# A change to a kernel

A Trainium2 kernel in Tile. Each change is traced through the code before it is run; then its result is given, and at the end why.

## The inputs

From the reference program:

~~~python
D_MODEL = 2048
BATCH = 1
SEQ = 256
DEPTH = 1
CHUNK = 64
Q_BLOCK = 128
EPS = 1e-6
MLA_HEADS = 8
MLA_Q_RANK = 512
MLA_KV_RANK = 512
MLA_NOPE = 128
MLA_ROPE = 64
MLA_V = 128
ROPE_THETA = 10000.0
MLA_WIDTH = MLA_HEADS * MLA_V
GLA_HEADS = 4
GLA_DK = 128
GLA_DV = 256
GLA_GATE_RANK = 16
GLA_GATE_NORMALIZER = 16.0
GLA_KEY = GLA_HEADS * GLA_DK
GLA_VAL = GLA_HEADS * GLA_DV
D_FF = 5632
N_MOD = 9
IN_SPLITS = (MLA_Q_RANK, MLA_KV_RANK, MLA_ROPE,
             GLA_KEY, GLA_KEY, GLA_VAL,
             GLA_GATE_RANK, GLA_VAL,
             D_MODEL, D_MODEL)
D_IN = sum(IN_SPLITS)
kernel_name = 'hybrid_mla_gla_macaron_adaln'
~~~

The reference program's inputs, by name, type and shape:

~~~text
x: float32 [1, 256, 2048]
c: float32 [1, 2048]
positions: int32 [1, 256]
w_ada: float32 [1, 2048, 18432]
b_ada: float32 [1, 18432]
g_ffn1: float32 [1, 2048]
w1_a: float32 [1, 2048, 5632]
w3_a: float32 [1, 2048, 5632]
w2_a: float32 [1, 5632, 2048]
g_mix: float32 [1, 2048]
w_in: float32 [1, 2048, 8272]
g_q_lat: float32 [1, 512]
w_uq: float32 [1, 512, 1536]
g_qn: float32 [1, 128]
g_qr: float32 [1, 64]
g_kv_lat: float32 [1, 512]
w_ukv: float32 [1, 512, 2048]
g_kn: float32 [1, 128]
g_kr: float32 [1, 64]
w_gk_up: float32 [1, 16, 512]
b_gk: float32 [1, 512]
g_gla: float32 [1, 256]
w_proj_a: float32 [1, 1024, 2048]
w_proj_b: float32 [1, 1024, 2048]
w_out: float32 [1, 2048, 2048]
g_ffn2: float32 [1, 2048]
w1_b: float32 [1, 2048, 5632]
w3_b: float32 [1, 2048, 5632]
w2_b: float32 [1, 5632, 2048]
g_final: float32 [1, 2048]
~~~

## The kernel

This version passes the check below. Parts that the changes do not touch are left out, as marked.

~~~python
import math
from contextlib import ExitStack, nullcontext
import numpy as np
import concourse.bass as bass
import concourse.tile as tile
from concourse import mybir
from concourse._compat import with_exitstack
F32 = mybir.dt.float32
F32R = mybir.dt.float32r
I32 = mybir.dt.int32
AF = mybir.ActivationFunctionType
ALU = mybir.AluOpType
AX = mybir.AxisListType
PSUM = bass.MemoryType.PSUM
P = 128
D = 2048
S = 256
TB = 2
KT = D // P
DFF = 5632
NC_FF = DFF // 512
H = 8
EPS = 1e-6
NEG = -3.0e38
MAGIC = 1.5 * 2.0 ** 23
INV2PI = [float.fromhex(v) for v in
# ... lines 27 to 32 stand in the diff
    PE, ACT, DVE, POOL, SP = nc.tensor, nc.scalar, nc.vector, nc.gpsimd, nc.sync
    const = ctx.enter_context(tc.tile_pool(name="const", bufs=1))
    wk = ctx.enter_context(tc.tile_pool(name="wk", bufs=2, reuse_waits="tile"))
    raws = ctx.enter_context(tc.tile_pool(name="raws", bufs=3, reuse_waits="tile"))
    hl = ctx.enter_context(tc.tile_pool(name="hl", bufs=6, reuse_waits="tile"))
    hTp = ctx.enter_context(tc.tile_pool(name="hTp", bufs=1, reuse_waits="tile"))
    psA = ctx.enter_context(tc.tile_pool(name="psA", bufs=2, space=PSUM, reuse_waits="tile"))
    psB = ctx.enter_context(tc.tile_pool(name="psB", bufs=4, space=PSUM, reuse_waits="tile"))
    def bank(name):
        return psB.tile([P, 512], F32, tag="bank", name=name)
    def acc_tile(name):
        return psA.tile([P, TB, 512], F32, tag="acc", name=name)
    def wkA(name):
        return wk.tile([P, 1024], F32, tag="wA", name=name)
# ... lines 47 to 55 stand in the diff
    rows = const.tile([P, 160], F32, name="rows")
    posi = const.tile([P, TB], I32, name="posi")
    ab = [const.tile([P, 2 * KT], F32, name=f"ab{i}") for i in range(3)]
    def rstd_of(dst, ss, n, width):
        t = wk.tile([P, 16], F32, tag="st", name="var", bufs=4)
        DVE.tensor_scalar(t[:, :width], ss, scalar1=1.0 / n, scalar2=EPS, op0=ALU.mult, op1=ALU.add)
        POOL.tensor_tensor(dst, t[:, :width], mhalf[:, :width], op=ALU.pow)
    def load_unit(ap, width=2048, pool=None):
        raw = pool() if pool else raws.tile([P, 2048], F32, tag="raw", name="raw")
        SP.dma_start(raw[:, :width], ap)
        return raw
    last_cast = [None]
    def split_raw(raw, src_cols, n):
        res = []
        per = max(1, (src_cols // n) // 2)
        k = 0
        while k * n < src_cols:
            w = min(per * n, src_cols - k * n)
            wh = hl.tile([P, 1024], F32R, tag="wh", name="wh")
            wl = hl.tile([P, 1024], F32R, tag="wl", name="wl")
            src = raw[:, k * n:k * n + w]
            last_cast[0] = ACT.copy(wh[:, :w], src)
            DVE.tensor_tensor(wl[:, :w], src, wh[:, :w].bitcast(F32), op=ALU.subtract)
            for q in range(w // n):
                res.append((wh[:, q * n:(q + 1) * n], wl[:, q * n:(q + 1) * n]))
            k += w // n
        return res
    def unit_parts(ap, nkt, n):
        return split_raw(load_unit(ap, nkt * n), nkt * n, n)
    def mm3(out, xh, xl, wh, wl, start, stop):
        PE.matmul(out, xh, wh, start=start, stop=False)
        PE.matmul(out, xh, wl, start=False, stop=False)
        PE.matmul(out, xl, wh, start=False, stop=stop)
    rate = [0.0, 0.0]
    def gemm(acc, units, n=512, tbm=None, mid=None, hook=None):
        total = sum(u[1] for u in units)
        tbm = tbm or (0, 0)
        i = 0
        held = []
        def run(tb, parts, i, xs, k0):
            for j, (wh, wl) in enumerate(parts):
                xh, xl = xs(k0 + j, tb)
                out = acc[tb][:, :n] if isinstance(acc, list) else acc[:, tb, :n]
                mm3(out, xh, xl, wh, wl, start=(i + j == 0), stop=(i + j == total - 1))
        for ui, (ap, nkt, k0, xs) in enumerate(units):
            if hook and ui in hook:
                hook[ui]()
            parts = unit_parts(ap, nkt, n)
            if tbm[0] <= ui < tbm[1]:
                held.append((parts, i, xs, k0))
                run(0, *held[-1])
                if ui == tbm[1] - 1:
                    if mid:
                        mid()
                    for h in held:
                        run(1, *h)
            else:
                for j, part in enumerate(parts):
                    if hook and j > 0 and ui + j / nkt in hook:
                        hook[ui + j / nkt]()
                    for tb in range(TB):
                        run(tb, [part], i + j, xs, k0 + j)
            i += nkt
            rate[1] += rate[0]
            while rate[1] >= 1.0:
                fill(1)
                rate[1] -= 1.0
        if hook and len(units) in hook:
            hook[len(units)]()
    ada_q = []
    ada_done = set()
    def ada_unit(c_bc, j, kt, pool=None):
        ada_done.add((j, kt))
        raw = load_unit(a["w_ada"][j, kt], pool=pool)
        dst = mod[:, j * 16 + kt:j * 16 + kt + 1]
        DVE.scalar_tensor_tensor(out=raw, in0=raw, scalar=1.0, in1=c_bc, op0=ALU.mult,
                                 op1=ALU.mult, accum_out=dst)
    def fill(k):
        while k > 0 and ada_q:
            ada_q.pop(0)()
            k -= 1
    def need(j, kt):
        while (j, kt) not in ada_done:
            fill(1)
# ... lines 140 to 166 stand in the diff
        need(3 * i, hi - 1)
        need(3 * i + 1, hi - 1)
        t = wk.tile([P, 16], F32, tag="st", name="modt", bufs=4)
        w = hi - lo
        DVE.tensor_tensor(ab[i][:, KT + lo:KT + hi], mod[:, sh + lo:sh + hi],
                          cols[:, C_BADA + sh + lo:C_BADA + sh + hi], op=ALU.add)
        DVE.tensor_tensor(t[:, :w], mod[:, sc + lo:sc + hi],
                          cols[:, C_BADA + sc + lo:C_BADA + sc + hi], op=ALU.add)
        DVE.scalar_tensor_tensor(out=ab[i][:, lo:hi], in0=t[:, :w], scalar=1.0,
                                 in1=cols[:, c_g + lo:c_g + hi], op0=ALU.add, op1=ALU.mult)
    def gate_rows(pool, i, scale, name):
        j = 3 * i + 2
        g = pool.tile([P, D], F32, tag="ring", name=name)
        have = set()
        def cols_of(kg):
            if kg not in have:
                have.add(kg)
                need(j, kg * 4 + 3)
                col = wk.tile([P, 16], F32, tag="st", name="gcol", bufs=4)
                k0 = j * 16 + kg * 4
                DVE.tensor_tensor(col[:, 0:4], mod[:, k0:k0 + 4],
                                  cols[:, C_BADA + k0:C_BADA + k0 + 4], op=ALU.add)
                if scale != 1.0:
                    DVE.tensor_scalar(col[:, 0:4], col[:, 0:4], scalar1=scale, scalar2=None, op0=ALU.mult)
                ps = bank("gate_ps")
                PE.transpose(ps[:4, :P], col[:, 0:4], ident)
                row = wk.tile([4, P], F32, tag="grow", name="gate_row", bufs=1)
                ACT.copy(row, ps[:4, :P])
                dst = a["scratch"][i, kg * 512:(kg + 1) * 512]
                POOL.dma_start(dst.rearrange("(k n) -> k n", k=4), row)
                POOL.dma_start(g[:, kg * 512:(kg + 1) * 512],
                               dst.rearrange("(o n) -> o n", o=1).to_broadcast([P, 512]))
            return g[:, kg * 512:(kg + 1) * 512]
        return cols_of
    ss_t = const.tile([P, TB, 4], F32, name="ss_t")
    rs_t = const.tile([P, TB], F32, name="rs_t")
    def sumsq_chunk(tb, n, eng=ACT):
        j = wkA("junk")
        xv, acc = x_sb[:, tb, n * 512:(n + 1) * 512], ss_t[:, tb, n:n + 1]
        if eng is ACT:
            ACT.activation(j[:, :512], xv, AF.Square, accum_out=acc)
        else:
            DVE.scalar_tensor_tensor(out=j[:, :512], in0=xv, scalar=1.0, in1=xv, op0=ALU.mult,
                                     op1=ALU.mult, accum_out=acc)
    def finish_rstd(tb):
        t = wk.tile([P, 16], F32, tag="st", name="ssum", bufs=4)
        DVE.tensor_reduce(t[:, 0:1], ss_t[:, tb, 0:3], axis=AX.X, op=ALU.add)
        DVE.tensor_scalar(t[:, 1:2], t[:, 0:1], scalar1=1.0 / D, scalar2=EPS, op0=ALU.mult, op1=ALU.add)
        DVE.tensor_scalar(t[:, 2:3], ss_t[:, tb, 3:4], scalar1=1.0 / D, scalar2=t[:, 1:2],
                          op0=ALU.mult, op1=ALU.add)
        POOL.tensor_tensor(rs_t[:, tb:tb + 1], t[:, 2:3], mhalf[:, 0:1], op=ALU.pow)
    def new_hT_tb(tb):
        return (hTp.tile([P, KT, P], F32R, tag=f"hTh{tb}", name="hTh"),
                hTp.tile([P, KT, P], F32R, tag=f"hTl{tb}", name="hTl"))
    def next_hT(i):
        hT = []
        def then(tb):
            hT.append(new_hT_tb(tb))
            for kg in range(4):
                with tc.high_priority() if kg == 0 else nullcontext():
                    norm_T(hT, i, tb, kg * 4, 4)
        return hT, then
    def new_hT():
        return [new_hT_tb(tb) for tb in range(TB)]
    def xs_of(hT):
# ... lines 232 to 244 stand in the diff
        hf = wkB("hf")
        for k in range(nk):
            kt = k0 + k
            o, s_ = hf[:, k * P:(k + 1) * P], ps[:, k * P:(k + 1) * P]
            if k % 2 == 0 and not early:
                DVE.tensor_scalar(o, s_, scalar1=ab[i][:, kt:kt + 1],
                                  scalar2=ab[i][:, KT + kt:KT + kt + 1], op0=ALU.mult, op1=ALU.add)
            else:
                ACT.activation(o, s_, AF.Identity, scale=ab[i][:, kt:kt + 1],
                               bias=ab[i][:, KT + kt:KT + kt + 1])
        hi = hT[tb][0][:, k0:k0 + nk, :]
        lo = hT[tb][1][:, k0:k0 + nk, :]
        hv = hf[:, :w].rearrange("p (k t) -> p k t", k=nk)
        ACT.copy(hi, hv)
        DVE.tensor_tensor(lo, hv, hi.bitcast(F32), op=ALU.subtract)
    def ffn_act(acc1, acc3):
        s = wkA("silu")
        sv = s.rearrange("p (t n) -> p t n", t=TB)
        ACT.activation(sv, acc1, AF.Silu)
        g = wkB("gact")
        DVE.tensor_tensor(g.rearrange("p (t n) -> p t n", t=TB), acc3, sv, op=ALU.mult)
        return g
    def ffn_gT(g, ring, name):
        gT = ring.tile([P, 2, 4, S], F32R, tag="ring", name=name)
        for kk in range(2):
            ps = bank("gT_ps")
            for k in range(2):
                for tb in range(TB):
                    c0 = tb * 512 + (kk * 2 + k) * P
                    PE.transpose(ps[:, k * S + tb * P:k * S + (tb + 1) * P], g[:, c0:c0 + P], ident)
            pv = ps.rearrange("p (k t) -> p k t", k=2)
            hi = gT[:, 0, kk * 2:kk * 2 + 2, :]
            ACT.copy(hi, pv)
            DVE.tensor_tensor(gT[:, 1, kk * 2:kk * 2 + 2, :], pv, hi.bitcast(F32), op=ALU.subtract)
        return gT
    def resid(acc, g, n, tbs, tail=False, then=None):
        with tc.high_priority() if tail and n == 3 else nullcontext():
            resid_ops(acc, g, n, tbs, tail)
# ... lines 283 to 285 left out
    def resid_ops(acc, g, n, tbs, tail):
        nt = len(tbs)
        t = wkA("res")
        tv = t[:, :nt * 512].rearrange("p (t n) -> p t n", t=nt)
        av = acc[tbs[0]].unsqueeze(1) if nt == 1 else acc
        DVE.tensor_tensor(tv, av, g(n).unsqueeze(1).broadcast_to([P, nt, 512]), op=ALU.mult)
        xv = x_sb[:, tbs[0]:tbs[0] + nt, n * 512:(n + 1) * 512]
        DVE.tensor_tensor(xv, xv, tv, op=ALU.add)
        for tb in tbs if tail else ():
            sumsq_chunk(tb, n)
            if n == 3:
                finish_rstd(tb)
    def add_product(units, g, n, tail, then, tbm, hook=None):
        g(n)
        if tail and n == 3:
            y = [bank("y0"), bank("y1")]
            gemm(y, units, tbm=tbm, mid=lambda: resid(y, g, n, [0], True, then))
            resid(y, g, n, [1], True, then)
        else:
            y = acc_tile("y")
            gemm(y, units, hook=hook)
            resid(y, g, n, [0, 1], tail)
    def ffn_down(w2, chunks, gTs, flush, g, tail, after=None, then=None):
        def xs_g(i):
            return lambda k, tb: (gTs[i][:, 0, k, tb * P:(tb + 1) * P],
                                  gTs[i][:, 1, k, tb * P:(tb + 1) * P])
        for n in range(4):
            add_product([(w2[c, n], 4, 0, xs_g(i)) for i, c in enumerate(chunks)], g, n, tail, then,
                        (len(chunks) - 3, len(chunks)), hook={2: flush} if n == 0 else None)
            if after:
                after(n)
    def up_units(w, c, xs):
        return [(w[kg, c], 4, kg * 4, xs) for kg in range(4)]
    def ffn_up(w1, w3, chunks, ring, xs, first=False):
        gTs, late = [], []
        def flush():
            while late:
                gTs.append(ffn_gT(late.pop(0), ring, "gT"))
        for c in chunks:
            a1 = acc_tile("a1")
            gemm(a1, up_units(w1, c, xs), tbm=(0, 3) if first and c == chunks[0] else None)
            flush()
            a3 = acc_tile("a3")
# ... lines 329 to 422 stand in the diff
        def low_tiles():
            while lows:
                k0, n, hf = lows.pop(0)
# ... lines 426 to 527 stand in the diff
            ACT.dma_start(rows[:, 0:128], a["rows"][:, 0:128].to_broadcast([P, 128]))
            ACT.dma_start(rows[:, 128:160], a["freq"].to_broadcast([P, 32]))
        rate[0] = RATE
        g_row = gate_rows(f1r, 0, 0.5, "ga1")
        ffn_down(a["w2_a"], list(range(NPRO)), gTs, lambda: gTs.append(ffn_gT(g_of.pop(NPRO - 1), f1r, "gT")), g_row, False)
        chunks = range(NPRO, NC_FF)
        gTs, flush = ffn_up(a["w1_a"], a["w3_a"], chunks, f1r, xs)
        mod_cols(1, 0, 16, C_GMX)
        hT, then = next_hT(1)
        ffn_down(a["w2_a"], list(chunks), gTs, flush, g_row, True, after=lambda n: fill(1000 if n == 2 else 0),
                 then=then)
        rate[0] = 0.0
    xs = xs_of(hT)
    def parts_T(dst_hi, dst_lo, src):
        ACT.copy(dst_hi, src)
        DVE.tensor_tensor(dst_lo, src, dst_hi.bitcast(F32), op=ALU.subtract)
    def v3(t, n=512):
        return t.rearrange("p (t n) -> p t n", t=TB)[:, :, :n]
    win = a["w_in"]
    def in_units(i):
        return [(win[kg, i], 4, kg * 4, xs) for kg in range(4)]
    I_KV, I_GA, I_GO, I_H, I_GB = 0, 1, 5, 7, 11
    with tc.tile_pool(name="mx", bufs=1, reuse_waits="tile") as mx:
# ... lines 551 to 553 left out
        with tc.tile_pool(name="mla", bufs=1, reuse_waits="tile") as ml:
            posf = ml.tile([P, TB], F32, name="posf")
            DVE.tensor_copy(posf, posi)
            scr = wkA("scr")
            part = lambda i: scr[:, i * 64:(i + 1) * 64]
            ang = part(0)
# ... lines 560 to 564 left out
            a2 = part(1)
            DVE.tensor_tensor(a2, ang, a1r.bitcast(F32), op=ALU.subtract)
            turn, tx, tr = part(2), part(3), part(4)
            def frac(dst, src):
                DVE.tensor_scalar(tr, src, scalar1=MAGIC, scalar2=None, op0=ALU.add)
                DVE.tensor_scalar(tr, tr, scalar1=-MAGIC, scalar2=None, op0=ALU.add)
                DVE.tensor_tensor(dst, src, tr, op=ALU.subtract)
# ... lines 572 to 574 left out
            for i, (src, j) in enumerate(terms):
# ... lines 576 to 580 left out
                else:
                    DVE.tensor_tensor(turn, turn, tx, op=ALU.add)
            frac(turn, turn)
            tbv = lambda t: t.rearrange("p (t f) -> p t f", t=TB)
            sn, cs, nsn = tbv(part(5)), tbv(part(6)), tbv(part(7))
            def sin_of(dst):
# ... lines 587 to 589 left out
                ACT.activation(dst.rearrange("p t f -> p (t f)"), tx, AF.Sin)
            sin_of(sn)
            DVE.tensor_scalar(turn, turn, scalar1=0.25, scalar2=None, op0=ALU.add)
# ... lines 593 to 595 left out
            scale = 192.0 ** -0.5
            gq = part(8)
            DVE.tensor_scalar(gq, rows[:, 0:64], scalar1=scale, scalar2=None, op0=ALU.mult)
            tabs = []
            for g in (gq, rows[:, 64:128]):
# ... lines 601 to 608 left out
                tabs.append((ta, tb_))
            gqk = ml.tile([P, 1], F32, name="gqk")
            DVE.scalar_tensor_tensor(out=gqk, in0=cols[:, C_GQN:C_GQN + 1], scalar=scale,
                                     in1=cols[:, C_GKN:C_GKN + 1], op0=ALU.mult, op1=ALU.mult)
            def latent(parts, c_g, name):
                junk = wkA("junk")
                ss = wk.tile([P, 16], F32, tag="st", name="lss", bufs=4)
                rs = ml.tile([P, TB], F32, tag="lrs", name="lrs", bufs=2)
# ... lines 617 to 629 left out
                def finish():
                    for kk in range(2):
# ... lines 632 to 638 left out
                        for k in range(2):
                            kt = kk * 2 + k
# ... lines 641 to 646 left out
            acc = acc_tile("lat")
# ... lines 648 to 650 left out
            for u in range(8):
                if u == 2:
                    kv_done()
                for j, (wh, wl) in enumerate(unit_parts(a["w_qc"][u], 2, 592)):
                    k = u * 2 + j
                    for tb in range(TB):
                        xh, xl = xs(k, tb)
# ... lines 658 to 672 left out
            kss = wk.tile([P, 16], F32, tag="st", name="kss", bufs=4)
# ... lines 674 to 694 left out
            def gate_a(n, hook):
                acc = acc_tile("ga")
# ... lines 697 to 699 left out
            def mla_pair(hp, k_hook):
# ... lines 701 to 708 left out
                kss = wk.tile([P, 16], F32, tag="st", name="kss", bufs=4)
                DVE.tensor_reduce(kss[:, 0:4], sk[:, :512].rearrange("p (g d) -> p g d", g=4),
                                  axis=AX.X, op=ALU.add)
# ... lines 712 to 721 left out
                st = {}
                def queries(hook):
# ... lines 724 to 728 left out
                    qss = wk.tile([P, 16], F32, tag="st", name="qss", bufs=4)
                    for tb in range(TB):
                        DVE.tensor_reduce(qss[:, tb * 2:tb * 2 + 2],
                                          sqv[:, tb, 0:256].rearrange("p (h d) -> p h d", h=2),
                                          axis=AX.X, op=ALU.add)
                        DVE.tensor_reduce(qss[:, 4 + tb * 2:6 + tb * 2],
                                          sqv[:, tb, 256:384].rearrange("p (h d) -> p h d", h=2),
                                          axis=AX.X, op=ALU.add)
# ... lines 737 to 757 left out
                def keys_T():
                    st["k"] = ml.tile([P, 2, S], F32, tag="kT", name="kT")
                    ACT.copy(flat(st["k"]), tr("kT_ps", kn, P))
                def queries_T():
                    st["q"] = ml.tile([P, 2, S], F32, tag="qT", name="qT")
# ... lines 763 to 776 left out
                        mxs = wk.tile([P, 16], F32, tag="st", name="mxs", bufs=4)
# ... lines 778 to 808 left out
            for hp in range(1, 4):
                parts = mla_pair(hp, {0: probs_T, 1: outputs})
# ... lines 811 to 816 left out
        for n in range(4):
            acc = acc_tile("pa")
# ... lines 819 to 822 left out
        with tc.tile_pool(name="late", bufs=1, reuse_waits="tile") as lt, ExitStack() as ctx2:
            c_bc = load_c(lt)
# ... lines 825 to 828 left out
            with tc.tile_pool(name="gla", bufs=1, reuse_waits="tile") as gl:
# ... lines 830 to 864 left out
                def gla_head(h, hook):
# ... lines 866 to 891 left out
                    st = gl.tile([P, 3, 256], F32, tag="st3", name="st3")
# ... lines 893 to 928 left out
                        gss = wk.tile([P, 16], F32, tag="st", name="gss", bufs=4)
# ... lines 930 to 956 left out
                def gate_b(n, hook=None):
                    acc = acc_tile("gb")
# ... lines 959 to 962 left out
                def proj_b(n, sb):
                    acc = acc_tile("pb")
# ... lines 965 to 975 left out
            def merge_T(kg):
                for tb in range(TB):
                    ps = bank("mT_ps")
                    for k in range(4):
                        PE.transpose(ps[:, k * P:(k + 1) * P],
                                     m_sb[:, tb, (kg * 4 + k) * P:(kg * 4 + k + 1) * P], ident)
                    parts_T(mT[tb][0][:, kg * 4:kg * 4 + 4, :], mT[tb][1][:, kg * 4:kg * 4 + 4, :],
# ... lines 983 to 988 left out
            lt2 = ctx2.enter_context(tc.tile_pool(name="late2", bufs=1, reuse_waits="tile"))
            g_row = gate_rows(lt2, 1, 1.0, "ga2")
            hT, then = next_hT(2)
            for n in range(4):
                if n == 3:
                    fill(1000)
                    mod_cols(2, 0, 16, C_GF2)
                add_product([(a["w_out"][kg, n], 4, kg * 4, xs_of(mT)) for kg in range(4)],
                            g_row, n, True, then, (1, 4), hook={1: lambda: merge_T(3)} if n == 0 else None)
            rate[0] = 0.0
    with tc.tile_pool(name="f2", bufs=1, reuse_waits="tile") as f2, \
            tc.tile_pool(name="f2r", bufs=7, reuse_waits="tile") as f2r:
        xs = xs_of(hT)
        c_bc = load_c(f2)
        q_ada(c_bc, 8)
        rate[0], rate[1] = 0.5, -4.0
        gTs, flush = ffn_up(a["w1_b"], a["w3_b"], range(6), f2r, xs, True)
        fill(1000)
        g_row = gate_rows(f2r, 2, 0.5, "ga3")
        ffn_down(a["w2_b"], list(range(6)), gTs, flush, g_row, False)
        chunks = range(6, NC_FF)
        gTs, flush = ffn_up(a["w1_b"], a["w3_b"], chunks, f2r, xs)
        gfin = f2.tile([P, D], F32, tag="cbc", name="gfin")
        ACT.dma_start(gfin, a["g_final"].to_broadcast([P, D]))
        def scale_g(n):
            if n < 3:
                for tb in range(TB):
                    xv = x_sb[:, tb, n * 512:(n + 1) * 512]
                    DVE.tensor_tensor(xv, xv, gfin[:, n * 512:(n + 1) * 512], op=ALU.mult)
        def finish(tb):
            r = rs_t[:, tb:tb + 1]
            part = lambda n: x_sb[:, tb, n * 512:(n + 1) * 512]
            DVE.scalar_tensor_tensor(out=part(3), in0=part(3), scalar=r, in1=gfin[:, 1536:2048],
                                     op0=ALU.mult, op1=ALU.mult)
            SP.dma_start(a["out"][tb, :, 1536:2048], part(3))
            ACT.mul(part(0), part(0), r)
            ACT.dma_start(a["out"][tb, :, 0:512], part(0))
            DVE.tensor_scalar(part(2), part(2), scalar1=r, scalar2=None, op0=ALU.mult)
            SP.dma_start(a["out"][tb, :, 1024:1536], part(2))
            ACT.mul(part(1), part(1), r)
            ACT.dma_start(a["out"][tb, :, 512:1024], part(1))
        ffn_down(a["w2_b"], list(chunks), gTs, flush, g_row, True, after=scale_g, then=finish)
def _units(w):
    K, N = w.shape
    return np.ascontiguousarray(
        w.reshape(K // 512, 4, 128, N // 512, 512).transpose(0, 3, 2, 1, 4)
    ).reshape(K // 512, N // 512, 128, 2048)
def _cols(v):
    return v.reshape(-1, 128).T
def _layout(i):
    f = {k: np.asarray(v) for k, v in i.items()}
    r = {"x": f["x"].reshape(TB, P, D), "c": f["c"].reshape(1, D)}
    r["pos"] = f["positions"].reshape(TB, P).T
    r["w_ada"] = f["w_ada"][0].T.reshape(9, KT, P, D)
    cols = np.concatenate([_cols(f[k][0]) for k in (
        "b_ada", "g_ffn1", "g_mix", "g_ffn2", "g_q_lat", "g_kv_lat", "g_qn", "g_kn")], axis=1)
    r["rows"] = np.concatenate([f[k][0] for k in ("g_qr", "g_kr", "g_gla")]).reshape(1, 384)
    r["g_final"] = f["g_final"].reshape(1, D)
    for k in ("w1_a", "w3_a", "w2_a", "w1_b", "w3_b", "w2_b", "w_proj_a", "w_proj_b", "w_out"):
        r[k] = _units(f[k][0])
    w = f["w_in"][0]
    q, kv, kr, gq, gk, gv, glr, go, ga, gb = np.split(
        w, np.cumsum([512, 512, 64, 512, 512, 1024, 16, 1024, 2048]), axis=1)
    heads = [p for h in range(4) for p in (gq[:, h * 128:(h + 1) * 128], gk[:, h * 128:(h + 1) * 128],
                                           gv[:, h * 256:(h + 1) * 256])]
    r["w_in"] = _units(np.concatenate([kv, ga, go] + heads + [gb], axis=1))
    qc = np.concatenate([q[:, :256], kr, q[:, 256:], glr], axis=1)
    r["w_qc"] = qc.reshape(8, 2, P, 592).transpose(0, 2, 1, 3).reshape(8, P, 1184)
    u = f["w_uq"][0].reshape(4, P, 4, 2, 192)
    u = np.concatenate([u[..., :128].reshape(4, P, 4, 256), u[..., 128:].reshape(4, P, 4, 128)], axis=-1)
    r["w_uq"] = u.transpose(2, 1, 0, 3).reshape(4, P, 4 * 384)
    r["w_ukv"] = f["w_ukv"][0].reshape(4, P, 4, 512).transpose(2, 1, 0, 3).reshape(4, P, 2048)
    r["w_gk"] = np.concatenate([f["w_gk_up"][0], f["b_gk"].reshape(1, 512)], axis=0)
    t = np.arange(P)
    same = (t[:, None] // 64) == (t[None, :] // 64)
# ... lines 1064 to 1071 stand in the diff
    import concourse.bacc as bacc
    from concourse.bass_utils import run_bass_kernel_spmd
    arrays = _layout(inputs)
    nc = bacc.Bacc("TRN2", target_bir_lowering=False, num_devices=1)
    aps = {k: nc.dram_tensor(f"in_{k}", v.shape, mybir.dt.from_np(v.dtype), kind="ExternalInput").ap()
           for k, v in arrays.items()}
    aps["out"] = nc.dram_tensor("out", (TB, P, D), F32, kind="ExternalOutput").ap()
    aps["scratch"] = nc.dram_tensor("scratch", (3, D), F32).ap()
    with tile.TileContext(nc) as tc:
        layer_kernel(tc, aps)
    r = run_bass_kernel_spmd(nc, [{f"in_{k}": v for k, v in arrays.items()}], core_ids=[0])
    return r.results[0]["out"].reshape(1, S, D)
~~~

## The check

Each version is built for the chip and then run in the instruction-level simulator with its race detector on. The run must end, and the outputs must be finite and agree with the reference within bounds. A version can fail by a data race, a semaphore race, a deadlock, NaN or inf, wrong values, a read of memory that it has not written, or a refusal by the build. The simulator fills memory that was never written with NaN and refuses most reads of bytes that still belong to an earlier tile. Tile gives a tile its slot at its first write; tiles of one tag take their slots in the order in which the code first writes them, while other ready work may be reordered; a deadlock over slots is found when the kernel is built. The race detector takes semaphore waits and drains, with what follows from them, as order. Queue order serves between TensorE's matmuls and transposes, except in the row-tile case below; on another engine it does not order a compute instruction's write after an earlier compute instruction's read, whatever the distance. It also counts as data races, when nothing orders them, two engines on one PSUM bank and 32-partition quadrant, reads included; two matmuls from different row tiles of one tiling mode into one bank and quadrant; and two Pool instructions in which different Q7 cores both read or both write the same 16 partitions, the cores being counted from each operand's start partition. A wait on an engine's compute instruction covers its earlier compute instructions. Most reads of SBUF or PSUM bytes last written under another tensor's name are refused, padding included.

## Change 1, to the kernel above

~~~diff
--- before.py
+++ after.py
@@ -27,6 +27,21 @@
           ("0x1.46p-3", "-0x1.9f2p-16", "-0x1.1b2p-30", "0x1.106p-44", "-0x1.6bp-57")]
 C_BADA, C_GF1, C_GMX, C_GF2, C_GQL, C_GKV, C_GQN, C_GKN = 0, 144, 160, 176, 192, 196, 200, 201
 R_GQR, R_GKR, R_GGLA, R_FREQ = 0, 64, 128, 384
+NPRO = 6
+GROUPS = (1, 5, 10)
+STARTS = [sum(GROUPS[:g]) for g in range(len(GROUPS))]
+EVERY = [(c, wi) for c in range(NPRO) for wi in range(2)]
+FRONT = [[], EVERY[-4:], EVERY[:4]]
+def opening_order():
+    slots = []
+    for gi, (k0, nk) in enumerate(zip(STARTS, GROUPS)):
+        by_row = nk - 2 if gi == len(GROUPS) - 1 else nk
+        last = FRONT[gi + 1] if gi + 1 < len(GROUPS) else []
+        slots += [(gi, *e, k0 + k) for k in range(by_row) for e in FRONT[gi]]
+        slots += [(gi, *e, k0 + k) for e in FRONT[gi] for k in range(by_row, nk)]
+        slots += [(gi, *e, k0 + k) for e in EVERY if e not in FRONT[gi] + last for k in range(nk)]
+        slots += [(gi, *e, k0 + k) for e in last for k in range(nk)]
+    return [slots[q:q + 4] for q in range(0, len(slots), 4)]
 @with_exitstack
 def layer_kernel(ctx: ExitStack, tc: tile.TileContext, a: dict):
     nc = tc.nc
@@ -47,9 +62,9 @@
     def wkB(name):
         return wk.tile([P, 1024], F32, tag="wB", name=name)
     x_sb = const.tile([P, TB, D], F32, name="x_sb")
-    small = const.tile([P, 588], F32, name="small")
-    cols, ident, tri, strict, ind = (small[:, 0:202], small[:, 202:330], small[:, 330:458],
-                                     small[:, 458:586], small[:, 586:588])
+    small = const.tile([P, 604], F32, name="small")
+    cT, ident, cols, tri, strict, ind = (small[:, 0:16], small[:, 16:144], small[:, 144:346], small[:, 346:474],
+                                         small[:, 474:602], small[:, 602:604])
     mhalf = const.tile([P, 16], F32, name="mhalf")
     POOL.memset(mhalf, -0.5)
     mod = const.tile([P, 144], F32, name="mod")
@@ -140,27 +155,32 @@
     def q_ada(c_bc, j):
         for kt in range(KT):
             ada_q.append(lambda kt=kt: ada_unit(c_bc, j, kt))
-    WARM = 16
     warm = []
+    pacc = []
+    def keep_warm(n):
+        for _ in range(n):
+            tc.keep_in_program_order(PE.matmul(warm[0], warm[1], warm[1], start=True, stop=True))
     def load_c(pool, first=False):
         c_bc = pool.tile([P, D], F32, tag="cbc", name="c_bc")
         if not first:
             ACT.dma_start(c_bc, a["c"].to_broadcast([P, D]))
             ACT.activation(c_bc, c_bc, AF.Silu)
             return c_bc
-        SP.dma_start(c_bc[0:1, :], a["c"])
+        SP.dma_start(small[:, 0:144], a["small"][:, 0:144])
         ones = wkA("ones")[:, :P]
         POOL.memset(ones, 1.0)
+        warm.extend([pacc[0][:, 0, 0:P], ones])
         ACT.activation(mod[:, 0:16], mhalf, AF.Silu)
-        ACT.activation(c_bc[0:1, :], c_bc[0:1, :], AF.Silu)
+        sT = wk.tile([P, 16], F32, tag="st", name="silu_c", bufs=4)
+        ACT.activation(sT, cT, AF.Silu)
+        keep_warm(6)
         for kg in range(4):
             ps = bank("c_ps")
-            PE.matmul(ps, ones[0:1, :], c_bc[0:1, kg * 512:(kg + 1) * 512], start=True, stop=True)
+            for k in range(4):
+                tc.keep_in_program_order(
+                    PE.transpose(ps[:, k * P:(k + 1) * P], sT[:, kg * 4 + k:kg * 4 + k + 1].broadcast_to([P, P]), ident))
             ACT.copy(c_bc[:, kg * 512:(kg + 1) * 512], ps)
-        ps = bank("warm")
-        for _ in range(WARM):
-            PE.matmul(ps[:, 0:P], ones, ones, start=True, stop=True)
-        warm.extend([ps, ones])
+        keep_warm(12)
         return c_bc
     def mod_cols(i, lo, hi, c_g):
         sh, sc = 3 * i * 16, (3 * i + 1) * 16
@@ -232,13 +252,15 @@
         return lambda k, tb: (hT[tb][0][:, k, :], hT[tb][1][:, k, :])
     def norm_T(hT, i, tb, k0, nk):
         mod_T(hT, i, tb, k0, nk, xn_T(tb, k0, nk))
-    def xn_T(tb, k0, nk):
+    def xn_T(tb, k0, nk, in_order=False):
         w = nk * P
         xn = wkA("xn")
         ACT.mul(xn[:, :w], x_sb[:, tb, k0 * P:k0 * P + w], rs_t[:, tb:tb + 1])
         ps = bank("xT")
         for k in range(nk):
-            PE.transpose(ps[:, k * P:(k + 1) * P], xn[:, k * P:(k + 1) * P], ident)
+            t = PE.transpose(ps[:, k * P:(k + 1) * P], xn[:, k * P:(k + 1) * P], ident)
+            if in_order:
+                tc.keep_in_program_order(t)
         return ps
     def mod_T(hT, i, tb, k0, nk, ps, early=False):
         w = nk * P
@@ -329,94 +351,72 @@
             gemm(a3, up_units(w3, c, xs))
             late.append(ffn_act(a1, a3))
         return gTs, flush
-    NPRO = 6
-    GROUPS = (3, 6, 7)
-    FRONT = ((0, 0), (0, 1), (1, 0))
     ADA_END = 5
     RATE = 0.75
     with tc.tile_pool(name="f1", bufs=1, reuse_waits="tile") as f1, \
             tc.tile_pool(name="f1r", bufs=7, reuse_waits="tile") as f1r:
+        raws_of = opening_order()
+        last_group = len(GROUPS) - 1
+        late, gTs, todo, g_of, silu_of, sums = [], [], [], {}, {}, {}
+        n_raw = [0]
+        def ramp_raw():
+            n_raw[0] += 1
+            n = n_raw[0]
+            ring = (n % 5 in (2, 4) if n < 10 else n % 4 == 0) and not late and not gTs
+            return (f1r.tile([P, 2048], F32, tag="ring", name="raw") if ring else
+                    raws.tile([P, 2048], F32, tag="raw", name="raw"))
+        pacc.extend([acc_tile("pacc"), acc_tile("pacc")])
         c_bc = load_c(f1, True)
-        for tb in range(TB):
-            for hf in range(2):
-                SP.dma_start(x_sb[:, tb, hf * 1024:(hf + 1) * 1024],
-                             a["x"][tb, :, hf * 1024:(hf + 1) * 1024])
-        SP.dma_start(small, a["small"])
-        for tb in range(TB):
-            for n in range(4):
-                sumsq_chunk(tb, n, DVE)
-            finish_rstd(tb)
-        hT = new_hT()
-        xs = xs_of(hT)
-        sums = []
-        gTs = []
-        starts = [sum(GROUPS[:g]) for g in range(len(GROUPS))]
-        raws_of, first_use = [], {}
-        for gi, nk in enumerate(GROUPS):
-            cw = [(c, wi) for c in range(NPRO) for wi in range(2) if (c, wi) not in FRONT]
-            step = 1 if gi == 0 else 2
-            slots = [(gi, c, wi, k) for q in range(0, nk, step) for c, wi in FRONT
-                     for k in range(q, min(q + step, nk))]
-            slots += [(gi, c, wi, k) for c, wi in cw for k in range(nk)]
-            per = len(FRONT) if gi == 0 else 4
-            head = len(FRONT) * nk
-            groups = [slots[q:min(q + per, head)] for q in range(0, head, per)]
-            groups += [slots[q:q + 4] for q in range(head, len(slots), 4)]
-            for grp in groups:
-                for _, c, wi, k in grp:
-                    first_use.setdefault(starts[gi] + k, len(raws_of))
-                raws_of.append(grp)
-        before = [sum(len(g) for g in raws_of[:r]) for r in range(len(raws_of) + 1)]
         for kt in range(KT):
             for j in (1, 0):
-                ada_q.append(lambda kt=kt, j=j: ada_unit(
-                    c_bc, j, kt, lambda: ramp_raw(f1r if kt < GROUPS[0] else None)))
+                ada_q.append(lambda kt=kt, j=j: ada_unit(c_bc, j, kt, ramp_raw))
         n_ada = len(ada_q)
         for j in (2, 3, 4, 5):
             q_ada(c_bc, j)
         n_all = len(ada_q)
-        marks = [(before[first_use[k]], 2 * (k + 1)) for k in range(GROUPS[0])]
-        for gi in range(1, len(GROUPS)):
-            k = starts[gi] + GROUPS[gi] - 1
-            marks.append((before[first_use[k]], 2 * (k + 1)))
-        marks.append((before[-1], n_ada + ADA_END))
+        fill(1)
+        for tb in range(TB):
+            SP.dma_start(x_sb[:, tb, :], a["x"][tb])
+        fill(1)
+        SP.dma_start(small[:, 144:604], a["small"][:, 144:604])
+        hT = new_hT()
+        xs = xs_of(hT)
+        early = (2, 3, 5, 6, 7, 9, 10, 12)
+        marks = [(len(early) - 1, early[-1]), (27, n_ada), (len(raws_of), n_ada + ADA_END)]
         def target(r):
-            b = before[r]
-            for (b0, n0), (b1, n1) in zip(marks, marks[1:]):
-                if b <= b1:
-                    return n0 + (n1 - n0) * (b - b0) / max(1, b1 - b0)
-            return marks[-1][1]
-        xnT = {}
-        blocks = []
-        for k0, nk in zip(starts, GROUPS):
-            blocks += [(k0, nk)] if nk <= 4 else [(k0 + q, min(2, nk - q)) for q in range(0, nk, 2)]
-        edges = [k0 + nk for k0, nk in blocks]
-        cast = [None]
-        hfs = {}
-        def issue_xT(upto):
-            while blocks and blocks[0][0] <= upto:
-                k0, nk = blocks.pop(0)
-                with tc.issue_after(cast[0].ins) if cast[0] else nullcontext():
-                    ps = [xn_T(tb, k0, nk) for tb in range(TB)]
-                for k in range(nk):
-                    xnT[k0 + k] = [p[:, k * P:(k + 1) * P] for p in ps]
-        lows = []
-        hdone = [0]
+            if r < len(early):
+                return early[r]
+            for (r0, n0), (r1, n1) in zip(marks, marks[1:]):
+                if r <= r1:
+                    return n0 + (n1 - n0) * (r - r0) // (r1 - r0)
+        xnT, hfs, lows = {}, {}, []
+        h_rows = [(k, 1) for k in range(6)] + [(k, 2) for k in range(6, KT, 2)]
+        def x_block(tb, k0):
+            ps = xn_T(tb, k0, 4, True)
+            for k in range(4):
+                xnT[k0 + k, tb] = ps[:, k * P:(k + 1) * P]
+            return ps
+        def keep_x(tb, k0, ps):
+            ACT.copy(x_sb[:, tb, k0 * P:(k0 + 4) * P], ps)
+            for k in range(4):
+                xnT.pop((k0 + k, tb))
         def h_tiles():
-            while True:
-                k0 = hdone[0]
-                n = 1 if k0 < GROUPS[0] else next((b1 - k0 for b1 in edges if b1 > k0), 1)
-                if k0 >= KT or any((j, k) not in ada_done for j in range(2) for k in range(k0, k0 + n)):
+            while h_rows:
+                k0, n = h_rows[0]
+                if any((j, k) not in ada_done for j in range(2) for k in range(k0, k0 + n)):
                     return
-                hdone[0] += n
+                h_rows.pop(0)
                 mod_cols(0, k0, k0 + n, C_GF1)
-                issue_xT(k0)
                 hf = wkB("hf")[:, :TB * n * P].rearrange("p (t k n) -> p t k n", t=TB, k=n)
-                for tb in range(TB):
-                    for k in range(n):
-                        ACT.activation(hf[:, tb, k], xnT[k0 + k][tb], AF.Identity,
-                                       scale=ab[0][:, k0 + k:k0 + k + 1],
-                                       bias=ab[0][:, KT + k0 + k:KT + k0 + k + 1])
+                for k in range(n):
+                    scale, bias = ab[0][:, k0 + k:k0 + k + 1], ab[0][:, KT + k0 + k:KT + k0 + k + 1]
+                    if (k0 + k, 0) in xnT:
+                        for tb in range(TB):
+                            ACT.activation(hf[:, tb, k], xnT[k0 + k, tb], AF.Identity, scale=scale, bias=bias)
+                    else:
+                        ACT.activation(hf[:, :, k], x_sb[:, :, (k0 + k) * P:(k0 + k + 1) * P], AF.Identity,
+                                       scale=scale, bias=bias)
+                for tb in range(TB):
                     ACT.copy(hT[tb][0][:, k0:k0 + n, :], hf[:, tb])
                 lows.append((k0, n, hf))
                 hfs[k0] = hf
@@ -426,102 +426,100 @@
                 for tb in range(TB):
                     DVE.tensor_tensor(hT[tb][1][:, k0:k0 + n, :], hf[:, tb],
                                       hT[tb][0][:, k0:k0 + n, :].bitcast(F32), op=ALU.subtract)
-        parts = {}
-        late = []
-        front = {}
-        n_raw = [0]
-        issue_xT(0)
-        for _ in range(WARM // 2):
-            tc.keep_in_program_order(PE.matmul(warm[0][:, 0:P], warm[1], warm[1], start=True, stop=True))
-        def ramp_raw(pool):
-            if pool is None:
-                n_raw[0] += 1
-                pool = f1r if n_raw[0] % 4 == 0 and not late and not gTs else raws
-            return (f1r.tile([P, 2048], F32, tag="ring", name="raw") if pool is f1r else
-                    raws.tile([P, 2048], F32, tag="raw", name="raw"))
-        def evacuate(r, gi, c, wi, acc):
-            if gi == 0 and wi == 0:
-                sums.append(f1r.tile([P, 2, TB, 512], F32, tag="ring", name=f"sum{c}"))
-            if gi == 0:
-                if isinstance(acc, list):
-                    for tb in range(TB):
-                        ACT.copy(sums[c][:, wi, tb], acc[tb])
+        def pieces(e):
+            acc = pacc[slot_of[e]]
+            if isinstance(acc, list):
+                return [(acc[tb].unsqueeze(1), slice(tb, tb + 1)) for tb in range(TB)]
+            return [(acc, slice(0, TB))]
+        def add_up(e):
+            c, wi = e
+            if c not in sums:
+                sums[c] = [f1r.tile([P, 2, TB, 512], F32, tag="ring", name=f"sum{c}"), set()]
+            dst, have = sums[c]
+            for p, ts in pieces(e):
+                if wi in have:
+                    DVE.tensor_tensor(dst[:, wi, ts], p, dst[:, wi, ts], op=ALU.add)
                 else:
-                    ACT.copy(sums[c][:, wi], acc)
+                    ACT.copy(dst[:, wi, ts], p)
+            have.add(wi)
+        def silu(c):
+            silu_of[c] = wkA("silu")
+            ACT.activation(silu_of[c], sums[c][0][:, 0].rearrange("p t n -> p (t n)"), AF.Silu)
+        def glu(c):
+            g_of[c] = wkB("gact")
+            DVE.tensor_tensor(g_of[c], sums[c][0][:, 1].rearrange("p t n -> p (t n)"), silu_of.pop(c), op=ALU.mult)
+        def finished(r, gi, e):
+            if gi < last_group and e in FRONT[gi + 1] and e in FRONT_OPEN:
                 return
-            if isinstance(acc, list):
-                for tb in range(TB):
-                    DVE.tensor_tensor(sums[c][:, wi, tb], acc[tb], sums[c][:, wi, tb], op=ALU.add)
-            else:
-                DVE.tensor_tensor(sums[c][:, wi], acc, sums[c][:, wi], op=ALU.add)
-            if gi == len(GROUPS) - 1:
-                todo.append((r + 1, lambda: silu(c) if wi == 0 else glu(c)))
-                if wi == 1:
+            add_up(e)
+            free_slots.append(slot_of.pop(e))
+            if gi == last_group:
+                c, wi = e
+                todo.append((r + 1, lambda: glu(c) if wi else silu(c)))
+                if wi:
                     late.append(c)
                     if c < NPRO - 1:
                         todo.append((r + 3, lambda: gTs.append(ffn_gT(g_of.pop(c), f1r, "gT"))))
-        todo = []
-        g_of = {}
-        def silu(c):
-            front["pre", c] = wkA("silu")
-            ACT.activation(front["pre", c], sums[c][:, 0].rearrange("p t n -> p (t n)"), AF.Silu)
-        def glu(c):
-            g_of[c] = wkB("gact")
-            DVE.tensor_tensor(g_of[c], sums[c][:, 1].rearrange("p t n -> p (t n)"), front.pop(("pre", c)),
-                              op=ALU.mult)
         def do_todo(upto):
             with tc.issue_after(last_cast[0].ins):
                 for t in [t for t in todo if t[0] <= upto]:
                     todo.remove(t)
                     t[1]()
-        def product(acc, gi, c, wi, k):
+        def product(r, gi, e, k, weights):
+            first = e not in slot_of
+            if first:
+                slot_of[e] = free_slots.pop(0)
+            acc = pacc[slot_of[e]]
+            last = k == STARTS[gi] + GROUPS[gi] - 1
+            stop = last and not (gi < last_group and e in FRONT[gi + 1] and e in FRONT_OPEN)
             for tb in range(TB):
-                xh, xl = xs(starts[gi] + k, tb)
                 out = acc[tb] if isinstance(acc, list) else acc[:, tb, :]
-                if gi == 0 and (c, wi) in FRONT:
-                    PE.matmul(out, hfs[k][:, tb, 0], parts[gi, c, wi, k], start=(k == 0), stop=(k == GROUPS[0] - 1))
-                    continue
-                mm3(out, xh, xl, *parts[gi, c, wi, k], start=(k == 0), stop=(k == GROUPS[gi] - 1))
+                if gi == 0:
+                    PE.matmul(out, hfs[k][:, tb, 0], weights, start=first, stop=stop)
+                else:
+                    mm3(out, *xs(k, tb), *weights, start=first, stop=stop)
+            if last:
+                finished(r, gi, e)
+        FRONT_OPEN = FRONT[1][1:] + FRONT[2]
+        for tb in range(TB):
+            for n in range(4):
+                sumsq_chunk(tb, n, DVE if n % 2 else ACT)
+            finish_rstd(tb)
+            x_ps = x_block(tb, 0)
+            keep_warm(9)
+            if tb == 0:
+                held = x_ps
+        x_blocks = [lambda: keep_x(0, 0, held), lambda: keep_x(1, 0, x_ps)]
+        x_blocks += [lambda tb=tb, k0=k0: keep_x(tb, k0, x_block(tb, k0)) for k0 in (4, 8, 12) for tb in range(TB)]
+        pacc.append([bank("pacc0"), bank("pacc1")])
+        slot_of, free_slots = {}, [0, 1, 2]
+        x_again = [lambda tb=tb: SP.dma_start(x_sb[:, tb, :], a["x"][tb]) for tb in range(TB)]
         for r, grp in enumerate(raws_of):
             fill(int(target(r)) - (n_all - len(ada_q)))
-            if r < GROUPS[0]:
+            if r == 0:
                 h_tiles()
-                low_tiles()
-            raw = ramp_raw(None if r >= GROUPS[0] else raws)
-            b0 = 0
-            while b0 < len(grp):
-                b1 = b0 + 1
-                while b1 < len(grp) and grp[b1][:3] == grp[b0][:3]:
-                    b1 += 1
-                gi, c, wi, k = grp[b0]
-                while b0 < b1:
-                    kt = starts[gi] + grp[b0][3]
-                    w = min(b1 - b0, 4 - kt % 4)
-                    SP.dma_start(raw[:, b0 * 512:(b0 + w) * 512],
-                                 a[("w1_a", "w3_a")[wi]][kt // 4, c][:, (kt % 4) * 512:(kt % 4 + w) * 512])
-                    b0 += w
-            if r < GROUPS[0]:
-                for q, sl in enumerate(grp):
-                    parts[sl] = raw[:, q * 512:(q + 1) * 512]
+            raw = ramp_raw()
+            SP.dma_start(raw, a["w_open"][r])
+            if grp[0][0] == 0:
+                weights = [raw[:, q * 512:(q + 1) * 512] for q in range(4)]
             else:
-                for sl, part in zip(grp, split_raw(raw, len(grp) * 512, 512)):
-                    parts[sl] = part
-                cast[0] = last_cast[0]
+                if grp[0][0] == 1 and len(pacc) < 4:
+                    pacc.append([bank("pacc2"), bank("pacc3")])
+                    free_slots.insert(0, 3)
+                weights = split_raw(raw, 2048, 512)
                 do_todo(r)
             low_tiles()
             h_tiles()
-            if any(k0 <= starts[gi] + k for k0, n, _ in lows for gi, c, wi, k in grp):
+            if any(k0 <= k < k0 + n for k0, n, _ in lows for _, _, _, k in grp):
                 low_tiles()
-            if r + 1 < len(raws_of) and r >= GROUPS[0]:
-                issue_xT(int(target(r + 1)) // 2)
-            for gi, c, wi, k in grp:
-                if k == 0:
-                    front[c, wi] = (acc_tile("pacc") if (c, wi) != FRONT[-1] else
-                                    [bank("pacc0"), bank("pacc1")])
-                acc = front[c, wi]
-                product(acc, gi, c, wi, k)
-                if k == GROUPS[gi] - 1:
-                    evacuate(r, gi, c, wi, front.pop((c, wi)))
+            for q, ((gi, c, wi, k), w) in enumerate(zip(grp, weights)):
+                product(r, gi, (c, wi), k, w)
+                if gi == 0 and x_blocks and q < 3:
+                    x_blocks.pop(0)()
+            if not h_rows and x_again:
+                x_again.pop(0)()
+            if grp[-1][0] == last_group and (c, wi) not in FRONT[-1] and 3 in free_slots:
+                free_slots.remove(3)
         do_todo(len(raws_of) + 3)
         with tc.issue_after(last_cast[0].ins):
             ACT.dma_start(posi, a["pos"])
@@ -1064,8 +1062,11 @@
     tri = same & (t[:, None] <= t[None, :])
     strict = same & (t[:, None] > t[None, :])
     ind = (t[:, None] // 64) == np.arange(2)[None, :]
-    consts = np.concatenate([np.eye(P), tri, strict, ind], axis=1).astype(np.float32)
-    r["small"] = np.concatenate([cols, consts], axis=1)
+    consts = np.concatenate([tri, strict, ind], axis=1).astype(np.float32)
+    r["small"] = np.concatenate([f["c"].reshape(KT, P).T, np.eye(P, dtype=np.float32), cols, consts], axis=1)
+    r["w_open"] = np.stack([
+        np.concatenate([f[("w1_a", "w3_a")[wi]][0][k * P:(k + 1) * P, c * 512:(c + 1) * 512]
+                        for _, c, wi, k in slots], axis=1) for slots in opening_order()])
     r["freq"] = (10000.0 ** (-np.arange(0, 64, 2, dtype=np.float64) / 64)).astype(np.float32).reshape(1, 32)
     return {k: np.ascontiguousarray(v) for k, v in r.items()}
 def kernel(**inputs):
~~~

### Trace

1. Hunks in order.
 - Module level: `NPRO`, `GROUPS = (1, 5, 10)`, `STARTS`, `EVERY`, `FRONT` and `opening_order()`, which sets rows of four weight slots.
 - `small` grows from 588 to 604 columns, with `cT` and `ident` first.
 - `load_c`: c arrives transposed; 16 PE transposes replace four matmuls; `keep_warm` writes `pacc[0]`.
 - `xn_T` gains `in_order`.
 - Opening: ring choice in `ramp_raw`, both `acc` tiles held as `pacc`, two split DMAs of `small`, new `target`, `h_rows`, x blocks parked in `x_sb`, accumulator slots 0 to 3 (psA twice, psB pairs twice), `w_open` loads.
 - `_layout`: new order of `small`, new `w_open`.

2. `small`. The host concatenates 16 + 128 + 202 + 128 + 128 + 2 = 604 columns, matching the views `cT` 0:16, `ident` 16:144, `cols` 144:346, `tri`, `strict`, `ind`. The first DMA brings 0:144 before `ACT.activation(sT, cT, AF.Silu)`; the second brings the rest before the first `mod_cols`. Growth is 64 bytes a partition.

3. `load_c`. Does the transpose give c on all partitions? The input column `sT[:, kt]` is broadcast to [P, P], so row m of the output is `sT[n, kt]` = silu(c[kt*128+n]) for every m. That is the wanted row, four blocks to a bank. `cT[p, kt]` is c[kt*128+p] by `reshape(KT, P).T`. `keep_warm` writes only `pacc[0][:, 0, 0:P]`, with `start=True`, and the first product there also starts afresh.

4. Tag `wA` has two slots and `ones` holds one until the second `keep_warm(9)`. The junk and `xn` tiles take the other in turn; each `xn` ends with its transposes, which need nothing from `ones`. No cycle.

5. Row counts from `opening_order`.
 - Group 0: `FRONT[0]` is empty, 8 entries then 4, k=0: 12 slots, rows 0 to 2.
 - Group 1: `by_row` = 5; 20 slots for `FRONT[1]`, 20 for (2,0) to (3,1), 20 for `FRONT[2]`: 60 slots, rows 3 to 17.
 - Group 2: `by_row = nk - 2` = 8; 32 slots by row, 8 more for the last two k, then 8 entries of 10 = 80: 120 slots, rows 18 to 47.
 The total of 192 equals 12 × 16, so every weight block appears once.

6. Accumulator slots. In group 0 the three slots rotate; the ninth entry (4,0) takes slot 2 and, not being in `FRONT_OPEN`, is added up and freed. (4,1), (5,0), (5,1) then stay open in 0, 1, 2. Row 3 inserts slot 3 and (4,0) takes it with `first` true. All four finish at row 7, appending 3, 0, 1, 2. (2,0) to (3,1) rotate through them, and `FRONT[2]` opens in 3, 0, 1, 2. `free_slots.pop(0)` never meets an empty list here.

7. psB. Four banks: `pacc0`/`pacc1`, with the `xT` blocks rotating through the others in rows 0 to 2, when `x_blocks` pops 3 + 3 + 2 = 8. `pacc2`/`pacc3` are first written at row 3, after those. Could `gT_ps` of row 29 wait for ever? Slot 3 serves (2,0) in rows 28 to 30, then `free_slots.remove(3)` retires it at the end of row 30. Those (2,0) matmuls and their add do not read `gT`, so they can run ahead of the waiting transposes. No cycle appears in the printed lines.

8. x parking. Row 0 pops `keep_x(0, 0)` and `keep_x(1, 0)`, which remove both halves from `xnT` between calls of `h_tiles`. Only k=0 is read from PSUM; k=1 at row 2 takes the `x_sb` branch. k=4 is first needed at row 6, after its block was copied. Does `x_again` overwrite parked values too soon? `if not h_rows and x_again` holds it until every h row was issued, and the tile accesses order the reload after those reads.

9. Now who writes hT before each product? `h_tiles` writes a row only when both `(0, k)` and `(1, k)` are in `ada_done`; units are queued as j=1 then j=0 for each kt. Two were issued before the loop and `fill(int(target(r)) - (n_all - len(ada_q)))` makes the total issued equal to target(r).
 - r=0: target 2, k=0 ready.
 - r=2: 5, k=1 ready for row 3. r=3: 6, k=2 ready for row 4.
 - r=5: 9, k=3 ready. r=6: 10, k=4. r=7: 12, k=5. Each lands before that row's products, since `h_tiles()` is called first.

10. Middle and late trips, using marks (7, 12) and (27, 32), so target(r) = 12 + 20*(r-7)//20 = r + 5. The pairs are (6,2), (8,2), (10,2), (12,2), (14,2), needing 16, 20, 24, 28, 32 units.
 - Row 18 reads k=6: target 23, enough.
 - Row 20, k=8: 25 against 20. Row 22, k=10: 27 against 24. Row 24, k=12: 29 against 28.
 - Row 26: by step 5, rows 18 to 25 cover k=6 to 13, so row 26 holds (0,0) at k=14 and 15 and (0,1) at k=14 and 15. Its target is 31 against the 32 needed.

11. Is the missing unit issued some other way? Unit 31 is kt=15, j=1; unit 32 is kt=15, j=0. In row 26, `h_tiles` finds `(0, 15)` not in `ada_done` and returns, leaving (14,2) in `h_rows`. `low_tiles` handles only rows already in `lows`. `do_todo` has no entry due yet, as the first `finished` of group 2 comes later in row 26. `need` is called inside `mod_cols`, which `h_tiles` did not reach. Nothing else calls `fill`.

12. Consequence: `mm3(out, *xs(k, tb), *weights, ...)` in row 26 reads `hT[tb][0][:, 14, :]` and index 15, and both low tiles. These hT tiles are the first of their tags in `hTp`, with `bufs=1`; only k=0 to 13 have been written. The writes for k=14 and 15 are traced in row 27, so Tile sees them as writes after these reads and holds them back. The matmul reads NaN fill on every schedule. (1,0) and (1,1) in row 27 are fine, which shows the mark is one row late for this slot order.

13. Host `w_open` is [48, P, 2048], fp32, matching `raw` exactly. Six sums leave one ring slot for `raw` and `gT`, and `not late and not gTs` stops ring raws afterwards.

14. Ranking. The doubtful waits of step 7 close in the printed code. The certain fault is step 12: row 26 uses h tiles 14 and 15 one row before they are produced. The forecast is a read of never-written memory.

Verdict before the run: it reads memory that it has not written, or goes out of bounds (chance of passing: 4 in 100).

### Result

The version read memory that it had not written, or went out of bounds.

~~~text
RuntimeError: Attempt to read data for sbuf tensor hTh_154 (id: 22) accessed memory that's uninitialized
~~~

## Trying a fix

Steps 10 to 12 found it: `hTh_154` is an `hTh` tile, likely read at k=14 or 15 in row 26, where `target` gives 31 of 32 units. The repair must supply unit 32 by row 26; the mark `(27, n_ada)` is the line at fault.

~~~diff
--- before.py
+++ after.py
@@ -383,5 +383,5 @@
         xs = xs_of(hT)
         early = (2, 3, 5, 6, 7, 9, 10, 12)
-        marks = [(len(early) - 1, early[-1]), (27, n_ada), (len(raws_of), n_ada + ADA_END)]
+        marks = [(len(early) - 1, early[-1]), (26, n_ada), (len(raws_of), n_ada + ADA_END)]
         def target(r):
             if r < len(early):
~~~

With the mark at 26, `target` is still r + 5 for rows 7 to 25 and becomes 32 at row 26, so `h_tiles` writes k=14 and 15 and `low_tiles` completes them before the products. Row 26 issues two units, raws 57 and 58, neither a multiple of four, so no extra ring tile is taken. The first `x_again` moves to row 26, still after the h reads. A later fault hidden by the first remains the main risk, notably the four held banks near row 29. Chance of passing: 84 in 100.

The patched version passed the check.

The run confirms that moving the mark by one row removes the refused read and that nothing else in the version then fails in the simulator; it does not show which index was read, and the patched version was not run on a chip. The patch cures the fault. It adds no wait. It moves unit 32 from row 27 to row 26 and, because the last segment of `marks` now begins a row sooner, also moves units 33 and 34 one row earlier, to rows 31 and 35. The mark stays a number set by hand, so another change of `GROUPS` or `FRONT` would need it recounted.

## Why change 1 failed

The rule that decides the case is that the part of a tile that a matmul reads must be written in code order before it is read; it comes from the code and the message. The kernel before the change computed its marks: for the last k of each later group it used `before[first_use[k]]` with `2 * (k + 1)`, so the units followed the slot order. The change replaced that with a row number set by hand. A chip would be harmed: the code puts those products before their operand's producer, so old SBUF bytes enter the sums (not run).

The trace in hindsight. Steps 10 to 12 decided it; the 48 rows, the slot order and the earlier targets recount. Step 11 is false in "Nothing else calls `fill`": `gemm` calls `fill(1)`, and a later `after` lambda calls `fill(1000 if n == 2 else 0)`; none of these runs in row 26 before its products, so the conclusion holds. The patched version keeps the bank rotation, the `x_again` reload and the `w_open` layout of steps 6 to 8 and 13, so its pass shows that those raise nothing in the simulator.

To carry over. When a change reorders which weights a row consumes and also sets a hand-made schedule for the producers, compute the units issued at each row's start against the highest index that row reads, counting paired producer rows as needing both.
